# Latency trims at four points of a hand-synchronised fp32 two-layer kernel: the first weight load and split at start-up, the lambda step in the QKV loop, the conformer layer-norm mean and variance chain, and the last gate projection

A Trainium2 kernel in raw Bass, reviewed for correctness before it was run.

## The reference

~~~python
import math
import jax, jax.numpy as jnp
from jax import lax
import numpy as np
D_MODEL = 1024
BATCH = 1
SEQ = 256
DEPTH = 2
N_HEADS = 8
HEAD_DIM = 64
QK_WIDTH = 2 * N_HEADS * HEAD_DIM
V_WIDTH = N_HEADS * 2 * HEAD_DIM
Q_BLOCK = 128
ATTN_SCALE = HEAD_DIM ** -0.5
CONV_WIDTH = 31
D_FF = 3584
N_EXPERTS = 8
TOP_K = 2
PLE_DIM = 256
N_EVEN = (DEPTH + 1) // 2
N_ODD = DEPTH // 2
NORM_EPS = 1e-6
LN_EPS = 1e-5
kernel_name = 'hybrid_diffattn_conformer_moe_ple'
def rms_norm(x, g):
    xf = x.astype(jnp.float32)
    y = xf * lax.rsqrt(jnp.mean(xf * xf, axis=-1, keepdims=True) + NORM_EPS)
    return (y * g.astype(jnp.float32)).astype(x.dtype)
def layer_norm(x, g, b):
    xf = x.astype(jnp.float32)
    mu = jnp.mean(xf, axis=-1, keepdims=True)
    xc = xf - mu
    y = xc * lax.rsqrt(jnp.mean(xc * xc, axis=-1, keepdims=True) + LN_EPS)
    return (y * g.astype(jnp.float32) + b.astype(jnp.float32)).astype(x.dtype)
def diff_attention(h, w_qkv, w_o, g_q, g_k, lam_q1, lam_k1, lam_q2, lam_k2, g_sub, lambda_init):
    B, S, _ = h.shape
    qkv = h @ w_qkv
    q, k, v = jnp.split(qkv, [QK_WIDTH, 2 * QK_WIDTH], axis=-1)
    q = rms_norm(q.reshape(B, S, N_HEADS, 2, HEAD_DIM), g_q)
    k = rms_norm(k.reshape(B, S, N_HEADS, 2, HEAD_DIM), g_k)
    vf = v.reshape(B, S, N_HEADS, 2 * HEAD_DIM).astype(jnp.float32)
    f32 = jnp.float32
    lam = (jnp.exp(jnp.sum(lam_q1.astype(f32) * lam_k1.astype(f32)))
           - jnp.exp(jnp.sum(lam_q2.astype(f32) * lam_k2.astype(f32)))
           + lambda_init)
    n_blocks = S // Q_BLOCK
    q_blocks = q.reshape(B, n_blocks, Q_BLOCK, N_HEADS, 2, HEAD_DIM).transpose(1, 0, 2, 3, 4, 5)
    starts = jnp.arange(n_blocks, dtype=jnp.int32) * Q_BLOCK
    k_pos = jnp.arange(S, dtype=jnp.int32)
    def block(args):
        qi, start = args
        s = jnp.einsum('bqhcd,bkhcd->bhcqk', qi, k,
                       preferred_element_type=jnp.float32) * ATTN_SCALE
        q_pos = start + jnp.arange(Q_BLOCK, dtype=jnp.int32)
        causal = k_pos[None, :] <= q_pos[:, None]
        s = jnp.where(causal, s, -jnp.inf)
        a = jax.nn.softmax(s, axis=-1)
        a = a[:, :, 0] - lam * a[:, :, 1]
        return jnp.einsum('bhqk,bkhe->bqhe', a, vf)
    o = lax.map(block, (q_blocks, starts))
    o = o.transpose(1, 0, 2, 3, 4).reshape(B, S, N_HEADS, 2 * HEAD_DIM)
    o = rms_norm(o, g_sub) * (1.0 - lambda_init)
    return o.reshape(B, S, V_WIDTH).astype(h.dtype) @ w_o
def conformer_conv(h, w_pw1, b_pw1, w_dw, b_dw, ln_g, ln_b, w_pw2, b_pw2):
    u = h @ w_pw1 + b_pw1
    a, g = jnp.split(u, 2, axis=-1)
    u = a * jax.nn.sigmoid(g)
    u = lax.conv_general_dilated(
        u, w_dw[:, None, :].astype(u.dtype), window_strides=(1,),
        padding=[(CONV_WIDTH - 1, 0)],
        dimension_numbers=('NWC', 'WIO', 'NWC'),
        feature_group_count=D_MODEL) + b_dw
    u = jax.nn.silu(layer_norm(u, ln_g, ln_b))
    return u @ w_pw2 + b_pw2
def swiglu(h, w_gate, w_up, w_down):
    return (jax.nn.silu(h @ w_gate) * (h @ w_up)) @ w_down
def moe_swiglu(h, w_router, b_router, w_gate, w_up, w_down):
    logits = (h @ w_router).astype(jnp.float32) + b_router.astype(jnp.float32)
    top_vals, top_idx = lax.top_k(logits, TOP_K)
    top_w = jax.nn.softmax(top_vals, axis=-1)
    gates = jnp.sum(jax.nn.one_hot(top_idx, N_EXPERTS, dtype=jnp.float32)
                    * top_w[..., None], axis=-2).astype(h.dtype)
    out = jnp.zeros_like(h)
    for e in range(N_EXPERTS):
        out = out + gates[..., e:e + 1] * swiglu(h, w_gate[e], w_up[e], w_down[e])
    return out
def _normal(key, shape, scale):
    return jax.random.normal(key, shape, jnp.float32) * scale
def setup_inputs(seed: int = 0) -> dict:
    key = jax.random.key(seed)
    ks = jax.random.split(key, 34)
    D = D_MODEL
    return {
        'x': _normal(ks[0], (BATCH, SEQ, D), 1.0),
        'p': _normal(ks[1], (DEPTH, BATCH, SEQ, PLE_DIM), 1.0),
        'mix_norm_g': 1.0 + _normal(ks[2], (DEPTH, D), 0.02),
        'ffn_norm_g': 1.0 + _normal(ks[3], (DEPTH, D), 0.02),
        'attn_w_qkv': _normal(ks[4], (N_EVEN, D, 2 * QK_WIDTH + V_WIDTH), D ** -0.5),
        'attn_w_o': _normal(ks[5], (N_EVEN, V_WIDTH, D), V_WIDTH ** -0.5),
        'attn_g_q': 1.0 + _normal(ks[6], (N_EVEN, 2, HEAD_DIM), 0.02),
        'attn_g_k': 1.0 + _normal(ks[7], (N_EVEN, 2, HEAD_DIM), 0.02),
        'attn_lam_q1': _normal(ks[8], (N_EVEN, HEAD_DIM), 0.1),
        'attn_lam_k1': _normal(ks[9], (N_EVEN, HEAD_DIM), 0.1),
        'attn_lam_q2': _normal(ks[10], (N_EVEN, HEAD_DIM), 0.1),
        'attn_lam_k2': _normal(ks[11], (N_EVEN, HEAD_DIM), 0.1),
        'attn_g_sub': 1.0 + _normal(ks[12], (N_EVEN, 2 * HEAD_DIM), 0.02),
        'conv_w_pw1': _normal(ks[13], (N_ODD, D, 2 * D), D ** -0.5),
        'conv_b_pw1': _normal(ks[14], (N_ODD, 2 * D), 0.02),
        'conv_w_dw': _normal(ks[15], (N_ODD, CONV_WIDTH, D), CONV_WIDTH ** -0.5),
        'conv_b_dw': _normal(ks[16], (N_ODD, D), 0.02),
        'conv_ln_g': 1.0 + _normal(ks[17], (N_ODD, D), 0.02),
        'conv_ln_b': _normal(ks[18], (N_ODD, D), 0.02),
        'conv_w_pw2': _normal(ks[19], (N_ODD, D, D), D ** -0.5),
        'conv_b_pw2': _normal(ks[20], (N_ODD, D), 0.02),
        'ffn_w_gate': _normal(ks[21], (N_EVEN, D, D_FF), D ** -0.5),
        'ffn_w_up': _normal(ks[22], (N_EVEN, D, D_FF), D ** -0.5),
        'ffn_w_down': _normal(ks[23], (N_EVEN, D_FF, D), D_FF ** -0.5),
        'moe_w_router': _normal(ks[24], (N_ODD, D, N_EXPERTS), D ** -0.5),
        'moe_b_router': _normal(ks[25], (N_ODD, N_EXPERTS), 0.01),
        'moe_w_gate': _normal(ks[26], (N_ODD, N_EXPERTS, D, D_FF), D ** -0.5),
        'moe_w_up': _normal(ks[27], (N_ODD, N_EXPERTS, D, D_FF), D ** -0.5),
        'moe_w_down': _normal(ks[28], (N_ODD, N_EXPERTS, D_FF, D), D_FF ** -0.5),
        'ple_w_proj': _normal(ks[29], (DEPTH, PLE_DIM, D), PLE_DIM ** -0.5),
        'ple_norm_g': 1.0 + _normal(ks[30], (DEPTH, D), 0.02),
        'ple_gate_norm_g': 1.0 + _normal(ks[31], (DEPTH, D), 0.02),
        'ple_w_gate': _normal(ks[32], (DEPTH, D, D), D ** -0.5),
    }
def reference(x, p, mix_norm_g, ffn_norm_g, attn_w_qkv, attn_w_o, attn_g_q, attn_g_k,
              attn_lam_q1, attn_lam_k1, attn_lam_q2, attn_lam_k2, attn_g_sub,
              conv_w_pw1, conv_b_pw1, conv_w_dw, conv_b_dw, conv_ln_g, conv_ln_b,
              conv_w_pw2, conv_b_pw2, ffn_w_gate, ffn_w_up, ffn_w_down,
              moe_w_router, moe_b_router, moe_w_gate, moe_w_up, moe_w_down,
              ple_w_proj, ple_norm_g, ple_gate_norm_g, ple_w_gate):
    for i in range(DEPTH):
        j = i // 2
        h = rms_norm(x, mix_norm_g[i])
        if i % 2 == 0:
            lambda_init = 0.8 - 0.6 * math.exp(-0.3 * i)
            x = x + diff_attention(h, attn_w_qkv[j], attn_w_o[j], attn_g_q[j], attn_g_k[j],
                                   attn_lam_q1[j], attn_lam_k1[j], attn_lam_q2[j],
                                   attn_lam_k2[j], attn_g_sub[j], lambda_init)
        else:
            x = x + conformer_conv(h, conv_w_pw1[j], conv_b_pw1[j], conv_w_dw[j], conv_b_dw[j],
                                   conv_ln_g[j], conv_ln_b[j], conv_w_pw2[j], conv_b_pw2[j])
        h = rms_norm(x, ffn_norm_g[i])
        if i % 2 == 0:
            x = x + swiglu(h, ffn_w_gate[j], ffn_w_up[j], ffn_w_down[j])
        else:
            x = x + moe_swiglu(h, moe_w_router[j], moe_b_router[j],
                               moe_w_gate[j], moe_w_up[j], moe_w_down[j])
        e = rms_norm(p[i] @ ple_w_proj[i], ple_norm_g[i])
        gate = jax.nn.sigmoid(rms_norm(x, ple_gate_norm_g[i]) @ ple_w_gate[i])
        x = x + gate * e
    return x
_drawn_inputs = setup_inputs
def setup_inputs(seed=0):
    import zlib
    import numpy as np
    out = dict(_drawn_inputs(seed))
    spreads = {}
    factors = {'attn_g_q': 3.215,
     'attn_g_k': 2.838,
     'attn_lam_k1': 5.923,
     'attn_lam_q2': 8.0,
     'attn_g_sub': 8.185,
     'conv_b_pw1': 16.524,
     'conv_b_dw': 9.254,
     'conv_ln_b': 18.328,
     'conv_b_pw2': 11.808,
     'moe_b_router': 12.682,
     'ple_norm_g': 46.787,
     'ple_gate_norm_g': 30.373,
     'ffn_norm_g': 4.997,
     'conv_ln_g': 48.831}
    for name, (base, spread) in spreads.items():
        noise = np.random.default_rng([zlib.crc32(name.encode()), seed]).standard_normal(out[name].shape)
        drawn = base * np.exp(spread * noise) if base else spread * noise
        out[name] = __import__('jax').numpy.asarray(drawn.astype(out[name].dtype))
    for name, factor in factors.items():
        out[name] = (out[name] * factor).astype(out[name].dtype)
    return out
~~~

## The kernel before

This version passed the check below.

Parts that the change does not touch are left out, as marked.

~~~python
from contextlib import ExitStack
import concourse.bass as bass
from concourse import mybir
F32 = mybir.dt.float32
F32R = mybir.dt.float32r
I32 = mybir.dt.int32
ACT = mybir.ActivationFunctionType
ALU = mybir.AluOpType
AX = mybir.AxisListType.X
P = 128
CW = 512
UNIT = 2 * CW
N_CONSTS = 18
N_LATE = 6
TAPG = 8
CG = 32
RING = 14
SPLIT = 4
def program(nc, x, p, mix_norm_g, ffn_norm_g, attn_w_qkv, attn_w_o, attn_g_q, attn_g_k,
            attn_lam_q1, attn_lam_k1, attn_lam_q2, attn_lam_k2, attn_g_sub,
            conv_w_pw1, conv_b_pw1, conv_w_dw, conv_b_dw, conv_ln_g, conv_ln_b,
            conv_w_pw2, conv_b_pw2, ffn_w_gate, ffn_w_up, ffn_w_down,
            moe_w_router, moe_b_router, moe_w_gate, moe_w_up, moe_w_down,
            ple_w_proj, ple_norm_g, ple_gate_norm_g, ple_w_gate, out):
    _, S, D = x.shape
    T = S // P
    KT = D // P
    FF = ffn_w_gate.shape[2]
    STEPS = FF // CW
    NE = moe_w_router.shape[2]
    H = attn_w_o.shape[1] // P
    HD = P // 2
    TAPS = conv_w_dw.shape[1]
    NQKV = attn_w_qkv.shape[2] // CW
    NO = D // CW
    LIGHT = P // 2
    HW = CW // 2
    GW = 2 * CW
    GROUPS = 4
    EXTRA = P // 4
    QW = HW // 2
    NQ = 4
    BIG = P + EXTRA
    MAXPAIRS = 6
    NCOL = 16
    NENT = 2 * NE
    LAM0 = 0.2
    assert FF == 3 * GW + CW and (T, KT, STEPS, NE, H, NQKV, NO) == (2, 8, 7, 8, 8, 6, 2) and 3 * STEPS * 2 % RING == 0
    EPS, LN_EPS = 1e-6, 1e-5
    NEG = -1e30
    U_QKV = 0
    U_WO = U_QKV + 4 * NQKV
    U_FFN = U_WO + 4 * NO
    JOB = 3 * STEPS * 4
# ... lines 55 to 58 left out
    U_MOE = U_PW2 + 4 * NO
    U_PROJ1 = U_MOE
    U_GATE1 = U_PROJ1 + 2 + JOB
    U_END = U_GATE1 + 4 * NO
# ... lines 63 to 65 left out
    with ExitStack() as ctx:
        def sb(name, shape, dt=F32, to=ctx):
            return to.enter_context(nc.sbuf_tensor(name, shape, dt))
        def sem(name):
            return ctx.enter_context(nc.semaphore(name))
# ... lines 71 to 138 left out
        ps = ctx.enter_context(nc.psum_tensor("psum", [P, 8, CW], F32))
# ... lines 140 to 151 left out
        NV = 91
# ... lines 153 to 213 left out
        rdiag_done = sem("rdiag_done")
        rbc_ready = sem("rbc_ready")
        rbc_done = sem("rbc_done")
        glu_in = sem("glu_in")
        glu_sig = sem("glu_sig")
        glu_done = sem("glu_done")
        tap_pad_done = sem("tap_pad_done")
        x4_in = [sem(f"shifted_in{i}") for i in range(3)]
        w4_done = sem("tap_weights_done")
        conv4_used = sem("conv_block_done")
        convp_done = sem("convp_done")
        mean_ready = sem("mean_ready")
        mean_done = sem("mean_done")
        cent_done = sem("centred_done")
        csq_done = sem("csq_done")
        var_ready = sem("var_ready")
        cstd_done = sem("cstd_done")
        cn_done = sem("conv_normed_done")
        cs_done = sem("conv_silu_done")
        log_ready = sem("logits_ready")
        r_step = sem("router_exp")
        rm_done = sem("route_mask_done")
        cnt_ready = sem("counts_ready")
        tab_done = sem("job_table_done")
        hf_done = sem("h_rows_done")
# ... lines 239 to 259 left out
        ghTlo_done = sem("group_hidden_T_lo_done")
        xe_done = sem("gather_done")
        selg_done = sem("one_hot_gated_done")
        xehi_done = sem("gather_hi_done")
        xelo_done = sem("gather_lo_done")
        selT_ready = sem("one_hot_T_ready")
        selT_done = sem("one_hot_T_done")
        y_done = sem("y_done")
        sc_ready = sem("scatter_ready")
        sc_done = sem("scatter_added")
        dve_seq = sem("dve_seq")
        act_seq = sem("act_seq")
        out_ready = sem("out_ready")
        stored = sem("stored")
        def row_tile(f, s):
            if s == 3:
                return slice(f * P, (f + 1) * P)
            at = f // 2 * 2 * P
            return slice(at + f % 2, at + 2 * P, 2)
        def after(n, per, j):
            return n if j is None else j * per + n
        def job_counts(eng):
            return (eng.snap(eng.value_load(jtab[0:1, NCOL:NCOL + 1], min_val=1, max_val=MAXPAIRS)),
                    eng.snap(eng.value_load(jtab[0:1, NCOL + 1:NCOL + 2], min_val=5, max_val=3 + 2 * MAXPAIRS)))
        GATE = [0, 16, 40, 64]
        UP = [8, 32, 56, 68]
        DOWN = [24, 48, 72, 80]
        UNITS = [8, 8, 8, 4]
        LAST_T = 5
# ... lines 289 to 306 left out
        def raw(u):
            return ring[:, (u // 2) % RING, (u % 2) * UNIT:(u % 2 + 1) * UNIT]
        def shift(eng, blocks, groups, landed):
            for g in groups:
                for c in range(4):
                    n = min(X4W, TAPS + S - c)
                    eng.dma_start(x4[c * CG:(c + 1) * CG, blocks, g, 0:n],
                                  cT[g * CG:(g + 1) * CG, blocks, c:c + n]).then_inc(landed, 16)
        block = ctx.enter_context(nc.Block())
        @block.sync
        def _(sp):
            def load(piece, src, j, kt=4):
# ... lines 319 to 322 left out
                sp.dma_start(dst, src).then_inc(piece_in[slot], 16)
            def columns(first, w, chunk, j=None):
                for k in range(2):
                    load(first + k, w[k * 4 * P:(k + 1) * 4 * P, chunk * CW:(chunk + 1) * CW]
# ... lines 327 to 345 left out
            def shifted_copies():
                sp.wait_ge(lo_done, U_PW1 + 6)
                sp.wait_ge(glu_done, 1)
                shift(sp, slice(0, 4), range(4), x4_in[0])
                sp.wait_ge(lo_done, U_PW1 + 10)
                sp.wait_ge(glu_done, 2)
                shift(sp, slice(4, 6), range(0, 2), x4_in[1])
                shift(sp, slice(6, 8), range(0, 2), x4_in[2])
                sp.wait_ge(conv4_used, KT)
            def expert(first, wg, wu, wd, j=None):
                def wide(unit, w, s):
                    for i in range(4):
# ... lines 358 to 371 left out
                columns(first + GATE[3] // 2, wg, STEPS - 1, j)
                columns(first + UP[3] // 2, wu, STEPS - 1, j)
                rows(2)
                rows(3)
            for t in range(T):
                sp.dma_start(xres[:, t, :], x[0, t * P:(t + 1) * P, :]).then_inc(x_in, 16)
            for k in range(TAPG):
                n = min(4, TAPS - 4 * k)
                at = k % 4 * CG
                sp.dma_start(stage_t[k // 4][at:at + CG, 0:n * CG].rearrange("b (c n) -> b c n", n=CG),
                             conv_w_dw[0, 4 * k:4 * k + n, :].rearrange("c (b n) -> b c n", n=CG)
                             ).then_inc(consts_in, 16)
            sp.wait_ge(consts_in, 16 * N_CONSTS)
            for c in range(NQKV):
                columns((U_QKV + 4 * c) // 2, wqkv, c)
            for c in range(NO):
                columns((U_WO + 4 * c) // 2, wo, c)
            feed_forward(U_FFN // 2, ffn_w_gate[0], ffn_w_up[0], ffn_w_down[0],
                         proj=ple_w_proj[0])
            for c in range(NO):
                columns((U_GATE0 + 4 * c) // 2, ple_w_gate[0], c)
            for i, c in enumerate((0, 2, 1, 3)):
                columns((U_PW1 + 4 * i) // 2, wpw1, c)
            for c in range(NO):
                columns((U_PW2 + 4 * c) // 2, wpw2, c)
            expert(U_MOE // 2, moe_w_gate[0, 0], moe_w_up[0, 0], moe_w_down[0, 0])
# ... lines 398 to 410 left out
            for c in range(NO):
                for t in range(T):
                    sp.wait_ge(out_ready, T * c + t + 1)
                    sp.dma_start(out[0, t * P:(t + 1) * P, c * CW:(c + 1) * CW],
                                 xres[:, t, c * CW:(c + 1) * CW]).then_inc(stored, 16)
            sp.wait_ge(stored, 16 * NO * T)
        @block.gpsimd
        def _(pool):
            pool.memset(ident[:, :], 0.0).then_inc(pool_seq, 1)
            pool.memset(mask[:, :], 0.0).then_inc(pool_seq, 1)
            pool.memset(ones[:, :], 1.0).then_inc(pool_seq, 1)
            pool.wait_ge(pool_seq, 3)
            pool.affine_select(out=ident[:, :], in_=ident[:, :], compare_op=ALU.not_equal, fill=1.0,
# ... lines 424 to 428 left out
            pool.iota(iota[:, :], pattern=[[1, P]], base=0, channel_multiplier=0,
                      allow_small_or_imprecise_dtypes=True).then_inc(masks_done, 1)
            for i, src in enumerate((attn_lam_q1, attn_lam_k1, attn_lam_q2, attn_lam_k2)):
                pool.dma_start(lamv[:, i, :], src.broadcast_to([P, HD])).then_inc(late_in, 16)
            pool.dma_start(wr[:, :, :], moe_w_router[0].rearrange("(t p) e -> p t e", p=P)).then_inc(late_in, 16)
            pool.dma_start(rbias[:, :], moe_b_router.broadcast_to([P, NE])).then_inc(late_in, 16)
            def embedding_inputs(i):
                pool.dma_start((pnat, pnat1)[i][:, :, :], p[i, 0].rearrange("(t p) d -> p t d", p=P)).then_inc(p_in, 16)
                if i:
                    pool.wait_ge(x_half, 10)
                pool.dma_start(gbc[:, :], ple_norm_g[i:i + 1, :].broadcast_to([P, D])).then_inc((p_in, g_in)[i], 16)
            pool.wait_ge(x_half, 1)
            embedding_inputs(0)
            pool.wait_ge(cn_done, 1)
            pool.dma_start(cT[:, 0:4, 0:2 * P], conv_b_pw2[0:1, :].rearrange("a (c n) -> a c n", c=4)
                           .broadcast_to([P, 4, 2 * P])).then_inc(b_in, 16)
            pool.wait_ge(alo_done, 24)
            pool.dma_start(ysb[:, :], ffn_norm_g[1:2, :].broadcast_to([P, D])).then_inc(g_in, 16)
            pool.wait_ge(sc_ready, 8)
            embedding_inputs(1)
        @block.tensor
        def _(pe):
            def wait_unit(u, j):
                pe.wait_ge(lo_done, after(u + 1, JOB, j))
            def three(dst, ahi_, alo_, bhi_, blo_, first, last, **kw):
                pe.matmul(dst, ahi_, bhi_, start=first, stop=False, **kw)
                pe.matmul(dst, ahi_, blo_, start=False, stop=False, **kw)
                return pe.matmul(dst, alo_, bhi_, start=False, stop=last, **kw)
            def linear_unit(u, i, banks, tiles, j=None, ah=ahi, al=alo):
                wait_unit(u, j)
                s = u % SPLIT
                for k in range(2):
                    kt = 2 * i + k
                    cols = slice(k * CW, (k + 1) * CW)
                    for t in range(tiles):
                        rows = slice(t * P, (t + 1) * P)
                        last = three(ps[:, banks + t, :], ah[:, kt, rows], al[:, kt, rows],
                                     whi[:, s, cols], wlo[:, s, cols], kt == 0, kt == KT - 1)
                last.then_inc(unit_used, 1)
            def transpose_half(src, half, banks=4):
                for b in range(2):
                    bank = banks + 2 * half + b
                    for k in range(2):
                        for t in range(T):
                            kt = 4 * half + 2 * b + k
                            at = k * S + t * P
                            last = pe.transpose(ps[:, bank, at:at + P], src[:, t, kt * P:(kt + 1) * P],
                                                ident[:, :])
                    last.then_inc(tp_ready, 1)
            def x_transpose(update, half, banks=4):
                pe.wait_ge(x_half, 2 * (update - 1) + half + 1)
                transpose_half(xres, half, banks)
            def linear(u0, c0, chunks, stage, update=None):
                for c in range(chunks):
                    if c0 + c >= 2:
                        pe.wait_ge(chunk_free, c0 + c - 1)
                    for i in range(4):
                        if c == 0:
                            pe.wait_ge(alo_done, 4 * stage + i + 1)
                        linear_unit(u0 + 4 * c + i, i, 2 * ((c0 + c) % 2), T)
                        if update is not None and c == 1 and i == 1:
                            x_transpose(update, 0)
            def hidden_transpose(n, tiles, i):
# ... lines 492 to 496 left out
                last.then_inc(hT_ready, 1)
            def down(u, n, s, tiles, j, i, side=lambda place: None):
                pe.wait_ge(hTlo_done, after(n, STEPS, i))
                for i in range(4):
                    half = i // 2
                    wait_unit(u + i, j)
                    for k in range(2):
                        kt = 2 * (i % 2) + k
                        cols = slice(k * CW, (k + 1) * CW)
                        for t in range(tiles):
                            last = three(ps[:, 4 + 2 * half + t, :], hThi[:, t, kt * P:(kt + 1) * P],
                                         hTlo[:, t, kt * P:(kt + 1) * P], whi[:, (u + i) % SPLIT, cols],
                                         wlo[:, (u + i) % SPLIT, cols], s == 0 and kt == 0,
                                         s == STEPS - 1 and kt == 3)
                    last.then_inc(unit_used, 1)
                    if s == STEPS - 1:
                        side(STEPS + 2 + i)
# ... lines 514 to 622 left out
            def p_project(u, j, i, banks=0):
                pe.wait_ge(pTlo_done, i + 1)
                for k in range(2):
                    wait_unit(u + k, j)
                    s = (u + k) % SPLIT
                    for t in range(T):
                        if j is None and k == 0 and t == 1:
                            pe.wait_ge(hTlo_done, STEPS)
                        for half in range(2):
                            rows, cols = slice(t * P, (t + 1) * P), slice(half * CW, (half + 1) * CW)
                            last = three(ps[:, banks + 2 * t + half, :], (pThi, pThi1)[i][:, k, rows],
                                         (pTlo, pTlo1)[i][:, k, rows],
                                         whi[:, s, cols], wlo[:, s, cols], k == 0, k == 1)
                    last.then_inc(unit_used, 1 + i * k * JOB)
            def dense_side(place):
                if place == -1:
                    x_transpose(1, 1)
                    pe.wait_ge(alo_done, 8 + 2)
                    p_transpose(0, 4)
                if place == STEPS + 1:
                    pe.wait_ge(silu_done, STEPS)
                    p_project(U_PROJ0, None, 0)
                if place == STEPS + 4:
                    x_transpose(2, 0)
            feed_forward(U_FFN, 0, None, None, dense_side, gap=2)
            def gate(u_gate, stage, j, late, banks=4):
                for c in range(NO):
                    for n in range(4):
                        if c == 0:
                            pe.wait_ge(alo_done, 4 * stage + max(n, 1) + 1)
                        linear_unit(u_gate + 4 * c + n, n, banks + 2 * c, T, j)
                        if n == 1:
                            late(c)
            gate(U_GATE0, 3, None, lambda c: x_transpose(2 + c, 1 - c))
            pe.wait_ge(e_done, 1)
            for c in range(4):
                pe.wait_ge(chunk_free, C_PW1 + c - 1)
                for i in range(4):
                    u = U_PW1 + 4 * c + i
                    if c == 0:
                        pe.wait_ge(alo_done, 16 + i + 1)
                    wait_unit(u, None)
                    for k in range(2):
                        kt = 2 * i + k
                        for b in range(4):
                            cols = slice(k * CW + b * P, k * CW + (b + 1) * P)
                            bank, at = 2 * (c % 2) + b // 2, (b % 2) * S
                            last = three(ps[:, bank, at:at + S], whi[:, u % SPLIT, cols],
                                         wlo[:, u % SPLIT, cols], ahi[:, kt, :], alo[:, kt, :],
                                         kt == 0 and b % 2 == 0, kt == KT - 1, skip_group_check=True)
                    last.then_inc(unit_used, 1)
                    if c == 0 and i == 1:
                        x_transpose(3, 1)
                if c == 0:
                    pe.wait_ge(rdiag_done, 1)
                    for t in range(T):
                        last = pe.matmul(ps[:, 4, t * P:(t + 1) * P], ones[:, :],
                                         xn[:, 0, S + t * P:S + (t + 1) * P], start=True, stop=True)
                    last.then_inc(rbc_ready, 1)
            for ch in range(KT):
                pe.wait_ge(x4_in[max(ch // 2 - 1, 0)], 16 * 16)
                pe.wait_ge(w4_done, ch + 1)
                if ch >= 4:
                    pe.wait_ge(convp_done, ch - 3)
                for k in range(TAPG):
                    for g in range(4):
                        rows = slice(g * CG, (g + 1) * CG)
                        last = pe.matmul(ps[rows, 4 + ch % 4, 0:S], w4(ch)[:, k, rows],
                                         x4[:, ch, g, 4 * k:4 * k + S], start=k == 0, stop=k == TAPG - 1)
                last.then_inc(conv4_used, 1)
            pe.wait_ge(glu_done, 2)
            for ch in range(KT):
                pe.wait_ge(convp_done, ch + 1)
                last = pe.matmul(ps[:, 0, 0:S], ones[:, :], cy[:, ch, :], start=ch == 0, stop=ch == KT - 1)
            last.then_inc(mean_ready, 1)
            for b in range(KT):
                pe.wait_ge(csq_done, b // 4 + 1)
                last = pe.matmul(ps[:, 3, 0:S], ones[:, :], csq[:, b, :], start=b == 0, stop=b == KT - 1)
            last.then_inc(var_ready, 1)
            linear(U_PW2, C_PW2, NO, 5, update=4)
            x_transpose(4, 1)
            for t in range(T):
                rows = slice(t * P, (t + 1) * P)
                for kt in range(KT):
                    pe.wait_ge(alo_done, 24 + kt // 2 + 1)
                    for a in (ahi, alo):
                        last = pe.matmul(ps[:, 0, 2 * t * NE:2 * (t + 1) * NE], a[:, kt, rows], wr2[:, kt, :],
                                         start=kt == 0 and a is ahi, stop=kt == KT - 1 and a is alo)
            last.then_inc(log_ready, 1)
# ... lines 712 to 717 left out
            pe.matmul(ps[:, 1, 2 * NE:3 * NE], ones[:, :], m[:, 1, :], start=False,
                      stop=True).then_inc(cnt_ready, 1)
            def gather_rows(slots, bank):
                if slots == LIGHT:
# ... lines 722 to 880 left out
            def big_job(j):
# ... lines 882 to 1009 left out
                for half in range(2):
# ... lines 1011 to 1013 left out
                    for t in range(T):
                        rows, cols = slice(t * P, (t + 1) * P), slice(half * CW, (half + 1) * CW)
                        pe.matmul(ps[:, 2 + 2 * half + t, :], selT[:, rows], ysb[:, cols], start=True, stop=False)
                        pe.matmul(ps[:, 2 + 2 * half + t, :], selTl[:, rows], hid_row[:, cols],
                                  start=False, stop=True).then_inc(sc_ready, 1)
            light_job(0)
            big_job(1)
            pe.wait_ge(tab_done, 1)
            pairs, last = job_counts(pe)
            with pe.Fori(0, pairs) as i:
                light_job(2 * i + 2)
                small_job(2 * i + 3)
            with pe.Fori(2 * pairs + 2, last) as j:
                light_job(j, then_small=False)
            light_job(last, then_small=False, last_job=True)
            for half in range(2):
                x_transpose(5, half, 0)
            gate(U_GATE1, 7, last, lambda c: None, 0)
        @block.scalar
        def _(act):
            def split_hi(u, j):
                act.wait_ge(piece_in[(u // 2) % RING],
                            after(16 * (u // 2 // RING + 1), 16 * (JOB // 2 // RING), j))
                if u >= SPLIT:
                    act.wait_ge(unit_used, after(u - SPLIT + 1, JOB, j))
                act.activation(whi[:, u % SPLIT, :], raw(u), ACT.Copy).then_inc(hi_done, 1)
            split = Splitter(split_hi)
            own = Order(act, act_seq)
            rows = [(V_MIX, mix_norm_g, 16), (V_FFN, ffn_norm_g, 16), (V_PLEG, ple_gate_norm_g, 16),
                    (V_BPW1, conv_b_pw1, 16), (V_BDW, conv_b_dw, 8), (V_LNG, conv_ln_g, 8),
# ... lines 1044 to 1055 left out
            def root(r):
                act.wait_ge(sum_done, r)
                act.activation(std, ssum, ACT.Sqrt, bias=eps, scale=1.0 / D).then_inc(std_done, 1)
            def hi_half(tp, half, gain, banks=4):
                for b in range(2):
                    act.wait_ge(tp_ready, tp + 2 * half + b + 1)
                    for k in range(2):
                        kt = 4 * half + 2 * b + k
                        ins = act.activation(ahi[:, kt, :], ps[:, banks + 2 * half + b, k * S:(k + 1) * S],
                                             ACT.Copy, scale=gain(kt))
                    ins.then_inc(ahi_done, 1)
            def vec(at):
                return lambda kt: vecs[:, at + kt:at + kt + 1]
            act.wait_ge(x_in, 16 * T)
            act.activation(xn[:, 0, :], xres[:, 0, :], ACT.Square, accum_out=ssum[:, 0:1]).then_inc(first_a, 1)
            act.wait_ge(first_a, 1)
            act.wait_ge(first_d, 1)
            act.activation(std, ssum, ACT.Sqrt, bias=eps, scale=1.0 / D).then_inc(first_std, 1)
            act.wait_ge(vecs_done, 1)
            for half in range(2):
                hi_half(0, half, vec(V_MIX))
            def qk_transposed(c):
                act.wait_ge(qkT_ready, c + 1)
                dst, gain = (qT, V_GQ) if c < 2 else (kT, V_GK)
                for t in range(T):
                    ins = act.activation(dst[:, 4 * (c % 2):4 * (c % 2) + 4, t * P:(t + 1) * P],
                                         ps[:, 4 + t, :].rearrange("p (h n) -> p h n", h=4), ACT.Copy,
                                         scale=vecs[:, gain:gain + 1])
                ins.then_inc(qkT_done, 1)
            for c in range(NQKV):
                q = U_QKV + 4 * c + 3
                pair = ps[:, 2 * (c % 2):2 * (c % 2) + 2, :]
                if c < 4:
                    split.to(q + 4)
                    act.wait_ge(unit_used, q + 1)
                    if c:
                        act.wait_ge(qk_ssq, c)
                    act.activation(xn[:, :, CW:D], pair, ACT.Square).then_inc(qk_sq, 1)
                    act.wait_ge(qk_ssq, c + 1)
                    act.activation(hstd, hsq, ACT.Sqrt, bias=eps, scale=1.0 / HD).then_inc(qk_std, 1)
                    split.to(q + 6)
                    qk_transposed(c)
                else:
                    split.to(q + 4)
                    act.wait_ge(unit_used, q + 1)
                    act.activation(v_sb[:, :, (c - 4) * CW:(c - 3) * CW], pair, ACT.Copy).then_inc(v_done, 1)
            act.activation(ident_r[:, :], ident[:, :], ACT.Copy)
            act.activation(mask_r[:, :], mask[:, :], ACT.Copy).then_inc(mask_r_done, 1)
            act.wait_ge(late_in, 16 * N_LATE)
            act.activation(wr2[:, :, 0:NE], wr[:, :, :], ACT.Copy).then_inc(wr_done, 1)
            act.wait_ge(lam_part, 1)
            act.activation(lamexp, lamsum, ACT.Exp).then_inc(lam_part, 1)
            def exps(h):
                act.wait_ge(max_done, h + 1)
# ... lines 1110 to 1139 left out
            head_out(H - 1)
            act.activation(hstd, hsq, ACT.Sqrt, bias=eps, scale=1.0 / P).then_inc(on_step, 1)
            for half in range(2):
                hi_half(4, half, lambda kt: gsub)
            def feed_forward(u0, n0, j, job):
# ... lines 1145 to 1148 left out
                for s in range(STEPS):
# ... lines 1150 to 1153 left out
                    split.to(u + 7)
                    act.wait_ge(unit_used, after(u + 4, JOB, j))
                    if n:
                        act.wait_ge(h_done, after(n, STEPS, job))
# ... lines 1158 to 1177 left out
            root(1)
            act.wait_ge(rstd_done, 1)
            feed_forward(U_FFN, 0, None, None)
            def embed_root(i, u_proj, j, banks=0, squares=emb):
                act.wait_ge(unit_used, after(u_proj + 2, JOB, j))
                for t in range(T):
                    ins = act.activation(squares[:, t, :],
                                         ps[:, banks + 2 * t:banks + 2 * t + 2, :].rearrange("p b n -> p (b n)"),
                                         ACT.Square, accum_out=hsq[:, t:t + 1])
                own.step(ins)
                act.activation(hstd[:, 0:2], hsq[:, 0:2], ACT.Sqrt, bias=eps, scale=1.0 / D).then_inc(e_std, 1)
            def gate_sigmoid(i, c, q, j, banks=4):
                act.wait_ge(unit_used, after(q + 1, JOB, j))
                if c:
                    act.wait_ge(chunk_free, (C_GATE1 if i else C_GATE0) + 1)
                for t in range(T):
                    act.activation(sgm[:, t, :], ps[:, banks + 2 * c + t, :], ACT.Sigmoid,
                                   scale=rstd[:, t:t + 1]).then_inc(sgm_done, 1)
            split.to(U_PROJ0 + 5)
            embed_root(0, U_PROJ0, None)
            q = U_GATE0 - 1
            split.to(q + 3)
            square_half(2, 0)
            hi_half(12, 0, vec(V_PLEG))
            split.to(q + 4)
            square_half(2, 1)
            split.to(q + 6)
            hi_half(12, 1, vec(V_PLEG))
            root(2)
# ... lines 1207 to 1222 left out
            act.wait_ge(rbc_ready, 1)
            act.activation(xn[:, 1, S:2 * S], ps[:, 4, 0:S], ACT.Copy).then_inc(rbc_done, 1)
            def sigmoids(cc):
                act.wait_ge(glu_in, cc + 1)
# ... lines 1227 to 1230 left out
                ins.then_inc(glu_sig, 1)
            def conv_out(ch):
                act.wait_ge(conv4_used, ch + 1)
                act.activation(cy[:, ch, :], ps[:, 4 + ch % 4, 0:S], ACT.Identity,
                               bias=vecs[:, V_BDW + ch:V_BDW + ch + 1]).then_inc(convp_done, 1)
            split.to(U_PW1 + 7 + 4)
            sigmoids(0)
            split.to(U_PW1 + 15 + 4)
            sigmoids(1)
            split.to(U_PW2 + 4)
            act.wait_ge(lo_done, U_PW1 + 10)
            act.wait_ge(glu_done, 2)
            shift(act, slice(4, 6), range(2, 4), x4_in[1])
            for ch in range(4):
                conv_out(ch)
            shift(act, slice(6, 8), range(2, 4), x4_in[2])
            for ch in range(4, KT):
                conv_out(ch)
            act.wait_ge(mean_ready, 1)
            act.activation(xn[:, 0, 0:S], ps[:, 0, 0:S], ACT.Copy, scale=1.0 / D).then_inc(mean_done, 1)
            for b in range(2):
                act.wait_ge(cent_done, b + 1)
                act.activation(csq[:, 4 * b:4 * b + 4, :], cy[:, 4 * b:4 * b + 4, :],
                               ACT.Square).then_inc(csq_done, 1)
            act.wait_ge(var_ready, 1)
            act.activation(xn[:, 0, CW:CW + S], ps[:, 3, 0:S], ACT.Sqrt, bias=lneps,
                           scale=1.0 / D).then_inc(cstd_done, 1)
            for b in range(KT):
                act.wait_ge(cn_done, b // 2 + 1)
                act.activation(csq[:, b, :], cy[:, b, :], ACT.Silu, bias=vecs[:, V_LNB + b:V_LNB + b + 1],
                               scale=vecs[:, V_LNG + b:V_LNG + b + 1]).then_inc(cs_done, 1)
                if b % 2:
                    act.wait_ge(cs_done, b + 1)
                    act.activation(ahi[:, b - 1:b + 1, :], csq[:, b - 1:b + 1, :], ACT.Copy).then_inc(ahi_done, 1)
            split.to(U_MOE)
            square_half(4, 0)
# ... lines 1267 to 1278 left out
            def rows_copy(slots, bank, n, j):
# ... lines 1280 to 1282 left out
                else:
                    for half in range(2):
                        act.wait_ge(rows_ready, after(n + half + 1, 2, j))
                        act.activation(rows_g[:, half, :], ps[:, bank + half, :], ACT.Copy).then_inc(rows_done, 1)
            def gather_light(n, j, bank=7, last_alone=False):
                act.wait_ge(xe_ready, after(n + 2, 2, j))
                act.activation(xe.rearrange("p (h k) n -> p k h n", h=2),
# ... lines 1290 to 1294 left out
            act.sem_inc(ghThi_done, GROUPS)
            def light_job(j, then_small=True, last_job=False):
                first = U_MOE + (2 if last_job else 0)
                def step(n):
# ... lines 1299 to 1442 left out
        def _(dve):
# ... lines 1444 to 1473 left out
            def add_half(half, q, banks, r):
                dve.wait_ge(unit_used, q + 1)
                cols = xres[:, :, half * CW:(half + 1) * CW]
                dve.tensor_tensor(cols, cols, ps[:, banks:banks + 2, :], ALU.add).then_inc(x_half, 1)
# ... lines 1478 to 1487 left out
            dve.wait_ge(first_std, 1)
            own.step(dve.reciprocal(rstd, std))
            for t in range(T):
                dve.tensor_scalar(xn[:, t, :], xres[:, t, :], rstd[:, t:t + 1], None,
                                  ALU.mult).then_inc(xn_done, 1)
            dve.wait_ge(vecsT_ready, 1)
            dve.tensor_copy(vecs[:, 0:NV], ps[:, 0, 0:NV])
            dve.tensor_copy(taps[:, :].rearrange("p (b k g) -> p k b g", k=TAPG, g=4),
                            ps[:, 0, P:3 * P].rearrange("p (k b g) -> p k b g", k=TAPG, g=4))
            own.step(dve.reduce_sum(ident4[:, :], ident[:, :].rearrange("p (c n) -> p n c", n=CG), AX))
            own.step(dve.tensor_scalar(gsub, vecs[:, V_GSUB:V_GSUB + 1], 1.0 - LAM0, None, ALU.mult))
            dve.sem_inc(vecs_done, 1)
            for half in range(2):
                lo_half(0, half, vec(V_MIX))
            dve.wait_ge(late_in, 16 * N_LATE)
            own.step(dve.tensor_tensor(lamv[:, 0:4:2, :], lamv[:, 0:4:2, :], lamv[:, 1:4:2, :], ALU.mult))
            dve.reduce_sum(lamsum, lamv[:, 0:4:2, :], AX).then_inc(lam_part, 1)
            for c in range(NQKV):
                q = U_QKV + 4 * c + 3
                pair = ps[:, 2 * (c % 2):2 * (c % 2) + 2, :]
                split.to(q + 4)
                if c < 4:
                    groups = "p t (g n) -> p t g n"
                    h16 = hsq.rearrange("p (t g) -> p t g", t=T)
                    dve.wait_ge(qk_sq, c + 1)
                    dve.tensor_reduce(h16, xn[:, :, CW:D].rearrange(groups, n=HD), AX,
                                      ALU.add).then_inc(qk_ssq, 1)
                    dve.wait_ge(qk_std, c + 1)
                    own.step(dve.reciprocal(hrstd, hstd))
                    if c:
                        dve.wait_ge(qkT_ready, c)
                    for t in range(T):
                        ins = dve.tensor_tensor(
# ... lines 1521 to 1541 left out
            own.step(dve.tensor_tensor(wr2[:, :, NE:2 * NE], wr[:, :, :], wr2[:, :, 0:NE].bitcast(F32), ALU.subtract))
            dve.wait_ge(lam_part, 2)
            own.step(dve.tensor_tensor(neglam, lamexp[:, 1:2], lamexp[:, 0:1], ALU.subtract))
            own.step(dve.tensor_scalar(neglam, neglam, -LAM0, None, ALU.add))
# ... lines 1546 to 1690 left out
            def glu_scale(cc):
                dve.wait_ge(unit_used, U_PW1 + 8 * cc + 8)
                rbc = xn[:, 1:2, S:2 * S].broadcast_to([P, 4, S])
                dve.tensor_tensor(csq[:, 0:4, :], ps[:, 2:4, :].rearrange("p b (a n) -> p (b a) n", n=S), rbc,
# ... lines 1695 to 1712 left out
            def tap_weights(b):
                if b >= 4:
                    dve.wait_ge(conv4_used, b - 3)
                dve.tensor_tensor(w4(b).rearrange("p k (g n) -> p (k g) n", n=CG),
                                  ident4[:, :].unsqueeze(1).broadcast_to([P, 4 * TAPG, CG]),
                                  taps[:, b * 4 * TAPG:(b + 1) * 4 * TAPG].unsqueeze(2)
                                  .broadcast_to([P, 4 * TAPG, CG]), ALU.mult).then_inc(w4_done, 1)
            for b in range(4):
                split.to(U_PW1 + 13 + 2 * b)
                dve.wait_ge(lo_done, U_PW1 + 10 + 2 * ((b + 1) // 2))
                tap_weights(b)
            split.to(U_PW1 + 15 + 4)
            glu_scale(1)
            split.to(U_PW2 + 4)
            glu(1)
            for b in range(4, KT):
                tap_weights(b)
            dve.wait_ge(mean_done, 1)
            for b in range(2):
                dve.tensor_tensor(cy[:, 4 * b:4 * b + 4, :], cy[:, 4 * b:4 * b + 4, :],
                                  xn[:, 0:1, 0:S].broadcast_to([P, 4, S]), ALU.subtract).then_inc(cent_done, 1)
            dve.wait_ge(cstd_done, 1)
            own.step(dve.reciprocal(xn[:, 1, 0:S], xn[:, 0, CW:CW + S]))
            for b in range(4):
                dve.tensor_tensor(cy[:, 2 * b:2 * b + 2, :], cy[:, 2 * b:2 * b + 2, :],
                                  xn[:, 1:2, 0:S].broadcast_to([P, 2, S]), ALU.mult).then_inc(cn_done, 1)
            for b in range(4):
                dve.wait_ge(ahi_done, 20 + b + 1)
                dve.tensor_tensor(alo[:, 2 * b:2 * b + 2, :], csq[:, 2 * b:2 * b + 2, :],
                                  ahi[:, 2 * b:2 * b + 2, :].bitcast(F32), ALU.subtract).then_inc(alo_done, 1)
            dve.wait_ge(b_in, 16)
            for t in range(T):
                row4 = xres[:, t, :].rearrange("p (a n) -> p a n", a=4)
# ... lines 1746 to 1800 left out
            FAR = 10000.0
# ... lines 1802 to 1828 left out
            NJ = NCOL - 1
# ... lines 1830 to 2063 left out
INPUTS = ["x", "p", "mix_norm_g", "ffn_norm_g", "attn_w_qkv", "attn_w_o", "attn_g_q", "attn_g_k",
# ... lines 2065 to 2069 left out
def kernel(**inputs):
# ... lines 2071 to 2075 left out
    for name in INPUTS:
        a = np.ascontiguousarray(inputs[name])
        arrays[f"in_{name}"] = a
        args.append(nc.dram_tensor(f"in_{name}", a.shape, mybir.dt.from_np(a.dtype), kind="ExternalInput").ap())
    args.append(nc.dram_tensor("out", inputs["x"].shape, F32, kind="ExternalOutput").ap())
# ... lines 2081 to 2084 left out
~~~

## The change

The change shortens several serial stretches. The first QKV weight chunk is loaded before the wait for constants, its first two units are split before the gain vectors are needed, and the lambda products move to the V part of the QKV loop. In the conformer norm, PE adds up six of the eight channel blocks before the last convolution block, and VectorE subtracts the mean straight from PSUM in pairs that feed the squares and variance matmuls sooner. The last gate chunk is computed token tile by token tile, so that the first tile's sigmoid, update and store overlap the second tile's matmuls.

~~~diff
--- before.py
+++ after.py
@@ -222,9 +222,8 @@
         w4_done = sem("tap_weights_done")
         conv4_used = sem("conv_block_done")
         convp_done = sem("convp_done")
         mean_ready = sem("mean_ready")
-        mean_done = sem("mean_done")
         cent_done = sem("centred_done")
         csq_done = sem("csq_done")
         var_ready = sem("var_ready")
         cstd_done = sem("cstd_done")
@@ -268,8 +267,9 @@
         sc_ready = sem("scatter_ready")
         sc_done = sem("scatter_added")
         dve_seq = sem("dve_seq")
         act_seq = sem("act_seq")
+        tile_done = sem("gate_tile_done")
         out_ready = sem("out_ready")
         stored = sem("stored")
         def row_tile(f, s):
             if s == 3:
@@ -380,10 +380,11 @@
                 at = k % 4 * CG
                 sp.dma_start(stage_t[k // 4][at:at + CG, 0:n * CG].rearrange("b (c n) -> b c n", n=CG),
                              conv_w_dw[0, 4 * k:4 * k + n, :].rearrange("c (b n) -> b c n", n=CG)
                              ).then_inc(consts_in, 16)
+            columns(U_QKV // 2, wqkv, 0)
             sp.wait_ge(consts_in, 16 * N_CONSTS)
-            for c in range(NQKV):
+            for c in range(1, NQKV):
                 columns((U_QKV + 4 * c) // 2, wqkv, c)
             for c in range(NO):
                 columns((U_WO + 4 * c) // 2, wo, c)
             feed_forward(U_FFN // 2, ffn_w_gate[0], ffn_w_up[0], ffn_w_down[0],
@@ -464,8 +465,23 @@
                         rows = slice(t * P, (t + 1) * P)
                         last = three(ps[:, banks + t, :], ah[:, kt, rows], al[:, kt, rows],
                                      whi[:, s, cols], wlo[:, s, cols], kt == 0, kt == KT - 1)
                 last.then_inc(unit_used, 1)
+            def linear_tiles(first, banks, j):
+                for t in range(T):
+                    rows = slice(t * P, (t + 1) * P)
+                    for i in range(4):
+                        u = first + i
+                        if t == 0:
+                            wait_unit(u, j)
+                        for k in range(2):
+                            kt, cols = 2 * i + k, slice(k * CW, (k + 1) * CW)
+                            ins = three(ps[:, banks + t, :], ahi[:, kt, rows], alo[:, kt, rows],
+                                        whi[:, u % SPLIT, cols], wlo[:, u % SPLIT, cols], kt == 0, kt == KT - 1)
+                        if t == T - 1:
+                            ins.then_inc(unit_used, 1)
+                    if t == 0:
+                        ins.then_inc(tile_done, 1)
             def transpose_half(src, half, banks=4):
                 for b in range(2):
                     bank = banks + 2 * half + b
                     for k in range(2):
@@ -644,10 +660,13 @@
                     p_project(U_PROJ0, None, 0)
                 if place == STEPS + 4:
                     x_transpose(2, 0)
             feed_forward(U_FFN, 0, None, None, dense_side, gap=2)
-            def gate(u_gate, stage, j, late, banks=4):
+            def gate(u_gate, stage, j, late, banks=4, last=False):
                 for c in range(NO):
+                    if last and c == NO - 1:
+                        linear_tiles(u_gate + 4 * c, banks + 2 * c, j)
+                        break
                     for n in range(4):
                         if c == 0:
                             pe.wait_ge(alo_done, 4 * stage + max(n, 1) + 1)
                         linear_unit(u_gate + 4 * c + n, n, banks + 2 * c, T, j)
@@ -678,8 +697,13 @@
                     for t in range(T):
                         last = pe.matmul(ps[:, 4, t * P:(t + 1) * P], ones[:, :],
                                          xn[:, 0, S + t * P:S + (t + 1) * P], start=True, stop=True)
                     last.then_inc(rbc_ready, 1)
+            def token_sums(blocks):
+                for ch in blocks:
+                    pe.wait_ge(convp_done, ch + 1)
+                    last = pe.matmul(ps[:, 0, 0:S], ones[:, :], cy[:, ch, :], start=ch == 0, stop=ch == KT - 1)
+                return last
             for ch in range(KT):
                 pe.wait_ge(x4_in[max(ch // 2 - 1, 0)], 16 * 16)
                 pe.wait_ge(w4_done, ch + 1)
                 if ch >= 4:
@@ -689,15 +713,13 @@
                         rows = slice(g * CG, (g + 1) * CG)
                         last = pe.matmul(ps[rows, 4 + ch % 4, 0:S], w4(ch)[:, k, rows],
                                          x4[:, ch, g, 4 * k:4 * k + S], start=k == 0, stop=k == TAPG - 1)
                 last.then_inc(conv4_used, 1)
-            pe.wait_ge(glu_done, 2)
-            for ch in range(KT):
-                pe.wait_ge(convp_done, ch + 1)
-                last = pe.matmul(ps[:, 0, 0:S], ones[:, :], cy[:, ch, :], start=ch == 0, stop=ch == KT - 1)
-            last.then_inc(mean_ready, 1)
+                if ch == KT - 2:
+                    token_sums(range(KT - 2))
+            token_sums(range(KT - 2, KT)).then_inc(mean_ready, 1)
             for b in range(KT):
-                pe.wait_ge(csq_done, b // 4 + 1)
+                pe.wait_ge(csq_done, b // 2 + 1)
                 last = pe.matmul(ps[:, 3, 0:S], ones[:, :], csq[:, b, :], start=b == 0, stop=b == KT - 1)
             last.then_inc(var_ready, 1)
             linear(U_PW2, C_PW2, NO, 5, update=4)
             x_transpose(4, 1)
@@ -1027,9 +1049,9 @@
                 light_job(j, then_small=False)
             light_job(last, then_small=False, last_job=True)
             for half in range(2):
                 x_transpose(5, half, 0)
-            gate(U_GATE1, 7, last, lambda c: None, 0)
+            gate(U_GATE1, 7, last, lambda c: None, 0, last=True)
         @block.scalar
         def _(act):
             def split_hi(u, j):
                 act.wait_ge(piece_in[(u // 2) % RING],
@@ -1070,8 +1092,9 @@
             act.activation(xn[:, 0, :], xres[:, 0, :], ACT.Square, accum_out=ssum[:, 0:1]).then_inc(first_a, 1)
             act.wait_ge(first_a, 1)
             act.wait_ge(first_d, 1)
             act.activation(std, ssum, ACT.Sqrt, bias=eps, scale=1.0 / D).then_inc(first_std, 1)
+            split.to(2)
             act.wait_ge(vecs_done, 1)
             for half in range(2):
                 hi_half(0, half, vec(V_MIX))
             def qk_transposed(c):
@@ -1186,12 +1209,16 @@
                                          ACT.Square, accum_out=hsq[:, t:t + 1])
                 own.step(ins)
                 act.activation(hstd[:, 0:2], hsq[:, 0:2], ACT.Sqrt, bias=eps, scale=1.0 / D).then_inc(e_std, 1)
             def gate_sigmoid(i, c, q, j, banks=4):
-                act.wait_ge(unit_used, after(q + 1, JOB, j))
+                by_tile = i == 1 and c == NO - 1
                 if c:
                     act.wait_ge(chunk_free, (C_GATE1 if i else C_GATE0) + 1)
                 for t in range(T):
+                    if by_tile and t == 0:
+                        act.wait_ge(tile_done, 1)
+                    elif by_tile or t == 0:
+                        act.wait_ge(unit_used, after(q + 1, JOB, j))
                     act.activation(sgm[:, t, :], ps[:, banks + 2 * c + t, :], ACT.Sigmoid,
                                    scale=rstd[:, t:t + 1]).then_inc(sgm_done, 1)
             split.to(U_PROJ0 + 5)
             embed_root(0, U_PROJ0, None)
@@ -1245,13 +1272,11 @@
                 conv_out(ch)
             shift(act, slice(6, 8), range(2, 4), x4_in[2])
             for ch in range(4, KT):
                 conv_out(ch)
-            act.wait_ge(mean_ready, 1)
-            act.activation(xn[:, 0, 0:S], ps[:, 0, 0:S], ACT.Copy, scale=1.0 / D).then_inc(mean_done, 1)
-            for b in range(2):
+            for b in range(4):
                 act.wait_ge(cent_done, b + 1)
-                act.activation(csq[:, 4 * b:4 * b + 4, :], cy[:, 4 * b:4 * b + 4, :],
+                act.activation(csq[:, 2 * b:2 * b + 2, :], cy[:, 2 * b:2 * b + 2, :],
                                ACT.Square).then_inc(csq_done, 1)
             act.wait_ge(var_ready, 1)
             act.activation(xn[:, 0, CW:CW + S], ps[:, 3, 0:S], ACT.Sqrt, bias=lneps,
                            scale=1.0 / D).then_inc(cstd_done, 1)
@@ -1496,16 +1521,18 @@
                             ps[:, 0, P:3 * P].rearrange("p (k b g) -> p k b g", k=TAPG, g=4))
             own.step(dve.reduce_sum(ident4[:, :], ident[:, :].rearrange("p (c n) -> p n c", n=CG), AX))
             own.step(dve.tensor_scalar(gsub, vecs[:, V_GSUB:V_GSUB + 1], 1.0 - LAM0, None, ALU.mult))
             dve.sem_inc(vecs_done, 1)
+            split.to(2)
             for half in range(2):
                 lo_half(0, half, vec(V_MIX))
-            dve.wait_ge(late_in, 16 * N_LATE)
-            own.step(dve.tensor_tensor(lamv[:, 0:4:2, :], lamv[:, 0:4:2, :], lamv[:, 1:4:2, :], ALU.mult))
-            dve.reduce_sum(lamsum, lamv[:, 0:4:2, :], AX).then_inc(lam_part, 1)
             for c in range(NQKV):
                 q = U_QKV + 4 * c + 3
                 pair = ps[:, 2 * (c % 2):2 * (c % 2) + 2, :]
+                if c == 4:
+                    dve.wait_ge(late_in, 16 * N_LATE)
+                    own.step(dve.tensor_tensor(lamv[:, 0:4:2, :], lamv[:, 0:4:2, :], lamv[:, 1:4:2, :], ALU.mult))
+                    dve.reduce_sum(lamsum, lamv[:, 0:4:2, :], AX).then_inc(lam_part, 1)
                 split.to(q + 4)
                 if c < 4:
                     groups = "p t (g n) -> p t g n"
                     h16 = hsq.rearrange("p (t g) -> p t g", t=T)
@@ -1726,12 +1753,13 @@
             split.to(U_PW2 + 4)
             glu(1)
             for b in range(4, KT):
                 tap_weights(b)
-            dve.wait_ge(mean_done, 1)
-            for b in range(2):
-                dve.tensor_tensor(cy[:, 4 * b:4 * b + 4, :], cy[:, 4 * b:4 * b + 4, :],
-                                  xn[:, 0:1, 0:S].broadcast_to([P, 4, S]), ALU.subtract).then_inc(cent_done, 1)
+            dve.wait_ge(mean_ready, 1)
+            for b in range(4):
+                pair = cy[:, 2 * b:2 * b + 2, :]
+                dve.scalar_tensor_tensor(pair, ps[:, 0:1, 0:S].broadcast_to([P, 2, S]), -1.0 / D, pair,
+                                         ALU.mult, ALU.add).then_inc(cent_done, 1)
             dve.wait_ge(cstd_done, 1)
             own.step(dve.reciprocal(xn[:, 1, 0:S], xn[:, 0, CW:CW + S]))
             for b in range(4):
                 dve.tensor_tensor(cy[:, 2 * b:2 * b + 2, :], cy[:, 2 * b:2 * b + 2, :],
~~~

## The check

The check is the build for the chip, then a run in the instruction-level simulator with its race detector on. The run must end, and the outputs must be finite and agree with the reference within bounds. The ways it can end:

A. it passes
B. a data race: two accesses to the same memory (SBUF, PSUM or DRAM) that nothing orders, a PSUM bank conflict among them
C. a semaphore race: a wait that different increments can meet, or an increment or clear that is not ordered with a wait and can change what the wait sees
D. deadlock or hang: instructions wait on each other for ever, whether the build finds the cycle, the simulator stops, or the run times out
E. NaN or inf turns up in an output or on the way
F. wrong values: finite, but they differ from the reference by more than the check allows
G. a read of memory that was never written or still holds another tile's data, or an access out of bounds
H. the build refuses the kernel: no space, an operand or instruction that the hardware rules do not allow, or a check of the builder such as low-precision accumulation
I. the chip stops the program with an error

## The review, before the run

**Bank 0, early token sums.** `pe.wait_ge(glu_done, 2)` is gone, and bank 0 still held GLU input. The first new write to it follows the convolution of `ch == 6`. That block waited `x4_in[2]` at 16*16 = 256. Two groups times four shifts from SP and the same from ACT make 16 DMAs of 16, so the wait needs every one. Both engines waited `glu_done` 2 before issuing them, so the GLU reads of banks 0 to 3 precede the sums. This also covers bank 3 for the variance.

**Progress of the early sums.** `token_sums(range(6))` needs `convp_done` 6. ACT produces it from `conv4_used` 6, already given. ACT's last shift, needed by block 6, comes after `conv_out(3)` only. There is no cycle. The group in bank 0 stays open while block 7 goes to bank 7, and `start`/`stop` still fall on blocks 0 and 7.

**Mean from PSUM.** DVE waits `mean_ready`. PE had waited `convp_done` 8, so ACT's writes of `cy` are ordered before the in-place update. The operation is `ps * (-1/D) + cy`, with one PSUM operand and an immediate scalar, which the VectorE rules allow. The next writer of bank 0 is `linear(U_PW2, ...)`. PE first waits `csq_done` 4, which needs `cent_done` 4, so all four reads of bank 0 have ended. The variance matmuls write bank 3 meanwhile, so no bank collides.

**Counts.** `cent_done` is now 4 increments against ACT waits 1 to 4. `csq_done` is 4 against `b // 2 + 1` for b in 0..7, at most 4. Each pair is complete before it is read. No shown reader of `mean_done` or `xn[:, 0, 0:S]` as mean remains.

**Last gate chunk.** `linear_tiles` keeps four units in four split slots for both tiles. Splitting them needs only `unit_used` of chunk 0, which still uses `linear_unit`. No unit follows, so withholding `unit_used` until tile 1 blocks nobody. It still gives four increments in order. `tile_done` gets one increment outside every loop and one wait at 1. ACT reads bank 2 while PE writes bank 3. The transposes that used banks 2 and 3 were consumed before `alo_done` 32, waited in chunk 0. The `last=True` keyword does not clash with the register passed third.

**Sigmoid waits.** For other chunks the `unit_used` wait moves behind `chunk_free`. DVE gives that from the earlier chunk's sigmoids, so there is no cycle. `sgm_done` counts are unchanged.

**Start-up.** SP loads pieces 0 and 1 before `consts_in`. Before the change, all 14 ring slots could be filled with no wait for the constant transposes, so the ring cannot hold the staged constants. ACT's `split.to(2)` needs only `piece_in[0]`, and DVE's needs `hi_done` 2. Neither depends on a later step of the other engine. PE may now start unit 0 before all of `alo` is done, but PE waits `alo_done` per unit, and bank 0's constant copies precede that in DVE order.

**Lambda.** Six `late_in` DMAs match `N_LATE`. The block at `c == 4` precedes both DVE's use of `wr` and ACT's wait on `lam_part` 1, and the second `lam_part` wait comes later still. No wait in the QKV loop needs it.

**Least trust.** ACT now writes `whi` slots 0 and 1 before `vecs_done`. Memory is tight: the `lo_done` waits ahead of the shifted copies and tap weights suggest they sit in ring space. If the hidden `stage` buffers shared bytes with `whi`, this would race with the constant transposes. Likewise `lamv` must now survive four QKV chunks. Nothing shown suggests either alias, and `whi` is a buffer needed for the whole kernel.

**Numerics.** Only the place of the 1/D scaling changes, in fp32. The pairwise squares are identical.

Chances: A 81, B 7, C 1, D 3, E 1, F 3, G 1, H 3, I 0.

Forecast: A

## The result

The version passed the check. It also gave the right result on a Trainium2 chip.

## Which parts matter

Each of these was run through the same check:

- the change without its part at lines 682 to 699 (from `for ch in range(KT):`) of the kernel before: failed with a data race ("RaceCondition: Single-core race (core 0) / READ(conv_square) without proper synchronization with prior op WRITE(conv_square) which is Activation instruction #358, but this READ is only synchronized with Activation instructions through #357. / Prior Instruction I-8379 : ACT Activation wait:S[centred_done]>=2 out=[dt.float32@conv_square_set+512:[[2048, 128], [1, 512]]] in=[dt.float32@conv_out_T_set+512:[[2048, 128], [1, 512]], 0, 1, 0] func=ActivationFunctionType.Square  update:S[csq_done]++1")

## Why

The run settles the outcome: the race detector found nothing, and the outputs agreed. One part was also tested by leaving it out.

**Squares and variance.** ACT now writes `csq` in four pairs of blocks, each followed by one increment: `csq[:, 2 * b:2 * b + 2, :]` with `.then_inc(csq_done, 1)`. PE reads block b after `pe.wait_ge(csq_done, b // 2 + 1)`. Blocks 0 and 1 need 1, blocks 2 and 3 need 2, and so on up to 4, so each read follows the write of its own pair.

With the PE part put back, the old `b // 4 + 1` lets blocks 0 to 3 start at 1. Block 2 can then be read before the second pair is written. The message names this write: it goes to `conv_square_set+512`, two blocks of 256 columns in, and it waits for `centred_done` at 2. PE was ordered only after the ACT instruction before it. Both ends of `csq_done` therefore had to change together.

**Bank 0 without the `glu_done` wait.** The dropped `pe.wait_ge(glu_done, 2)` was already implied. `token_sums` waits `convp_done`, and ACT runs every `conv_out` after its own `act.wait_ge(glu_done, 2)`. The `x4_in` waits for blocks 4 to 7 imply it too, since those shifts are issued after `glu_done` 2. Removing `glu_done` 2 from ACT's path and starting the sums before block 4 would lose both orders (not run).

**Progress of the early sums.** At `ch == KT - 2` PE has issued `conv4_used` 7 times, and `token_sums(range(KT - 2))` needs `convp_done` 6, which needs `conv4_used` 6. Summing all eight blocks there would hang. PE would wait for `convp_done` 8 inside trip 6, while ACT's `conv_out(7)` waits for `conv4_used` 8, which PE issues only after trip 7 (not run).

The open group stays whole because block 7's convolution writes bank 7. The Trainium skill's "PSUM — Partial Sum Buffer" page says that the first matmul of a group clears the written-bits of its own bank only.

**Mean read from PSUM.** `mean_ready` comes from the last sum matmul, and all reads of `cy` by PE precede it, so the in-place subtraction cannot overtake them. The next writer of bank 0 is the second pointwise projection. PE reaches it after `csq_done` 4, which follows `cent_done` 4, the last DVE read. The instruction has one PSUM tensor input and an immediate, within the limit on the same skill page. The result is `cy - sum / D`, as before.

**Last gate chunk.** Its banks are 2 for tile 0 and 3 for tile 1, so ACT may read one while PE writes the other. `tile_done` has one increment and one wait. `unit_used` still rises by four, on tile 1 only. Signalling it on tile 0 would declare each split slot free before tile 1 had used it; this is the last chunk, so no later unit shown would overwrite a slot, but the wait for tile 1's sigmoid would then be met too early (not run).

**Start-up and lambda.** ACT's early split needs only the first loaded piece, and no wait of its `split.to(2)` depends on DVE. The lambda step at `c == 4` comes before ACT's post-loop wait for `lam_part` 1 and before its own `lam_part` 2.

Not settled: only one part was left out on its own. The start-up, lambda and gate parts were not varied, and some of their lines are left out, such as the load body and the split helper. Their reasons rest on the lines printed and on the clean run of the whole.

## On a chip

The check looks for accesses that nothing orders, PSUM bank conflicts among them, and reported none. Such a conflict would matter on silicon: the skill's PSUM page says colliding readers can return wrong data, near the edge of the overlap even without an error. Here the version also gave the right result on a Trainium2 chip, which is a run at one timing and not a proof for all.

## The review in hindsight

The forecast was right. The step that the left-out run bears on is in the "Counts" paragraph: "`csq_done` is 4 against `b // 2 + 1` for b in 0..7, at most 4. Each pair is complete before it is read." The left-out run confirms that this match was needed, since the old divisor raced on the second pair.

The removal of the `glu_done` wait was also closed correctly, through the `x4_in` counts. A shorter proof was available: `convp_done` 1 already implies `glu_done` 2, because ACT waits for it before its first `conv_out`.

One small flaw is real. "Before the change, all 14 ring slots could be filled with no wait for the constant transposes" and "DVE gives that from the earlier chunk's sigmoids" are stated as facts, though the load body and the gate's DVE side are not printed. They should have been marked as inferences. The place given least trust, an alias of the staging buffers with `whi` or of `lamv`, produced no report.

## What to carry to other kernels

When a producer starts signalling in smaller pieces, recompute every consumer's wait from the new piece size; here the old divisor left a matmul's read of a block unordered with the write of that block. A total that still satisfies the last wait does not show that each earlier wait covers its own piece. When a wait is removed, find the remaining waits that imply it and follow them back to the same event.
